# A change to a kernel

A Trainium2 kernel in Tile. Each change is traced through the code before it is run; then its result is given, and at the end why.

## The inputs

From the reference program:

~~~python
D_MODEL = 1024
BATCH = 1
SEQ = 512
DEPTH = 2
GRID_W = 64
CTX_LEN = 256
ROPE_THETA = 10000.0
NORM_EPS = 1e-6
NEG = -1e30
BRANCH_WIDTH = D_MODEL // 2
N_BRANCH = 3
A_HEAD = 64
A_HEADS = BRANCH_WIDTH // A_HEAD
A_DECAY_LORA = 64
A_ICLR_LORA = 64
A_GN_EPS = 64e-5
A_SHIFT_COLS = 3 * BRANCH_WIDTH + 2 * A_DECAY_LORA + 2 * A_ICLR_LORA
B_HEADS = 8
B_NOPE = 64
B_ROPE = 32
B_QK = B_NOPE + B_ROPE
B_V = BRANCH_WIDTH // B_HEADS
B_Q_LORA = 256
B_KV_LORA = 128
B_PROJ_COLS = B_Q_LORA + B_KV_LORA + B_ROPE
Q_BLOCK = 128
C_HEAD = 64
C_HEADS = BRANCH_WIDTH // C_HEAD
C_KV_HEADS = 2
C_GROUP = C_HEADS // C_KV_HEADS
C_KV_WIDTH = C_KV_HEADS * C_HEAD
C_PROJ_COLS = BRANCH_WIDTH + 2 * C_KV_WIDTH
WINDOW = 128
W_BLOCK = 128
N_IN = IN_CUTS[-1] + N_BRANCH * D_MODEL
kernel_name = "hybrid_rwkv7_mla_swa_diffusion_block"
_first_inputs = setup_inputs
_narrow_inputs = setup_inputs
~~~

The reference program's inputs, by name, type and shape:

~~~text
x: float32 [1, 512, 1024]
c: float32 [1, 1024]
ctx: float32 [1, 256, 1024]
c_ctx: float32 [1024]
ada_w: float32 [2, 1024, 3072]
ada_b: float32 [2, 3072]
norm_g: float32 [2, 1024]
w_in: float32 [2, 1024, 7584]
a_mu_prev: float32 [2, 1792]
a_mu_next: float32 [2, 1792]
a_w0: float32 [2, 2, 512]
a_w_up: float32 [2, 2, 64, 512]
a_a0: float32 [2, 2, 512]
a_a_up: float32 [2, 2, 64, 512]
a_k_k: float32 [2, 512]
a_k_a: float32 [2, 512]
a_r_k: float32 [2, 8, 64]
a_gn_g: float32 [2, 512]
a_gn_b: float32 [2, 512]
b_q_ln: float32 [2, 256]
b_kv_ln: float32 [2, 128]
b_w_uq: float32 [2, 256, 768]
b_w_ukv: float32 [2, 128, 1024]
b_qn_g: float32 [2, 96]
b_kn_g: float32 [2, 96]
c_qn_g: float32 [2, 64]
c_kn_g: float32 [2, 64]
c_sink: float32 [2, 8]
w_branch_out: float32 [2, 3, 512, 1024]
w_out: float32 [2, 1024, 1024]
~~~

## The kernel

This version passes the check below. Parts that the changes do not touch are left out, as marked.

~~~python
import math
from contextlib import ExitStack, contextmanager
from itertools import chain
import numpy as np
import concourse.bass as bass
import concourse.tile as tile
from concourse import mybir
F32 = mybir.dt.float32
F32R = mybir.dt.float32r
BF16 = mybir.dt.bfloat16
AF = mybir.ActivationFunctionType
ALU = mybir.AluOpType
# ... lines 13 to 16 left out
T, NC, NL = 768, 256, 512
CTX, LAT = (0, NC), (NC, NL)
# ... lines 19 to 28 left out
PC = {}
# ... lines 30 to 35 left out
FC = {"bq": (0, 96), "bk": (96, 96), "cq": (192, 64), "ck": (256, 64), "sink": (320, 8)}
# ... lines 37 to 44 left out
def build(tc, A, out, dbg=None):
# ... lines 46 to 48 left out
    es = ExitStack()
    cpool = es.enter_context(tc.tile_pool(name="const", bufs=1))
    wpool = es.enter_context(tc.tile_pool(name="wts", bufs=2))
    spool = es.enter_context(tc.tile_pool(name="stage", bufs=2))
    gps = es.enter_context(tc.tile_pool(name="gps", bufs=2, space=PSUM))
    rps = es.enter_context(tc.tile_pool(name="rps", bufs=2, space=PSUM))
    dpool = es.enter_context(tc.tile_pool(name="scr", bufs=1, space=DRAM))
    bands = {}
    @contextmanager
    def band(b):
        keep, mine = tc.cur_priority, bands.get(b, b * 1000000)
        tc.cur_priority = mine
        yield
        bands[b] = tc.cur_priority
        tc.cur_priority = keep
    def mark(label):
        if dbg is not None:
            dbg.append((label, nc.next_id()))
# ... lines 67 to 83 left out
    S.activation(sc2, c2, AF.Tanh, scale=0.5)
# ... lines 85 to 104 left out
    def split_w(src, shape, tag, bufs=2, pool=wpool, fbufs=4, eng=G):
        w32 = pool.tile(shape, F32, tag=tag + "f", name=tag + "f", bufs=fbufs)
        WD.dma_start(w32.rearrange("p a f -> p (a f)") if len(shape) > len(src.shape) else w32, src)
        wh = pool.tile(shape, F32R, tag=tag + "h", name=tag + "h", bufs=bufs)
# ... lines 109 to 113 left out
    def gemm(src, nk, xh, xl, segs, wide=False):
        ps = [(rps.tile([P, 512], F32, tag="c", name="gc", bufs=CB) if wide and n == 512 else
               gps.tile([P, 512], F32, tag="g", name="g", bufs=GB))[:, 0:n] for (s0, n) in segs]
        for k0 in range(0, nk, 4):
            with band(SERVE):
                wh, wl = split_w(src[:, k0:k0 + 4, :], [P, 4, P], "w")
            for (s0, n), p in zip(segs, ps):
                for k in range(k0, k0 + 4):
                    for a, (wt, xt) in enumerate(((wh, xh), (wh, xl), (wl, xh))):
# ... lines 123 to 125 left out
    def ada(l, pp, mod, parts, eng):
        o, w = PC["ada_b"]
        for q in parts:
            ps = gps.tile([4, 512], F32, tag="m", name="modps", bufs=1)
            for k in range(KT):
                with band(SERVE):
                    wh, wl = split_w(A["ada_w"][l, q, k], [P, 4, P], "w", eng=eng)
                for i, wt in enumerate((wh, wl)):
                    mm(ps, sc4[:, k, :], wt.rearrange("p a f -> p (a f)"), start=(k == 0 and i == 0),
                       stop=(k == KT - 1 and i == 1))
                yield
# ... lines 137 to 143 left out
    def params(l):
# ... lines 145 to 148 left out
        D = {n: pp[:, o:o + w] for n, (o, w) in PC.items()}
        der = cpool.tile([P, 14 + 8 + 8 + 4 + 4], F32, tag="der", name="der", bufs=2)
        c0 = der[:, 0:14]
        V.tensor_tensor(c0, D["mup"], D["mun"], ALU.add)
        V.tensor_scalar(c0, c0, -1.0, 1.0, ALU.mult, ALU.add)
        V.tensor_scalar(der[:, 14:22], D["w0"], 0.5, None, ALU.mult)
        V.tensor_scalar(der[:, 22:30], D["a0"], 0.5, None, ALU.mult)
        V.tensor_scalar(der[:, 30:34], D["ka"], 0.5, None, ALU.mult)
        V.tensor_scalar(der[:, 34:38], D["ka"], -0.5, 1.0, ALU.mult, ALU.add)
        D.update(c0=c0, w0h=der[:, 14:22], a0h=der[:, 22:30], ka1=der[:, 30:34], ka0=der[:, 34:38])
        F = {n: fp[:, o:o + w] for n, (o, w) in FC.items()}
        return pp, D, F
    def psum_bcast(cols, tag="r"):
        return rps.tile([P, cols], F32, tag=tag, name="pr", bufs=RB)
    def head(l, xs, D, mod, hh, hl):
        gs = cpool.tile([P, KT, 2], F32, tag="gs", name="gs", bufs=2)
        V.tensor_scalar(gs, mod[:, 8:16, :], 1.0, None, ALU.add)
        V.tensor_tensor(gs, gs, D["norm_g"].unsqueeze(2).to_broadcast([P, KT, 2]), ALU.mult)
        with tc.tile_pool(name="headp", bufs=2) as hp:
            acc = hp.tile([P, T], F32, name="acc", bufs=1)
            for k in range(KT):
                if k == 0:
                    S.activation(acc, xs[:, k, :], AF.Square)
                else:
                    sq = hp.tile([P, T], F32, tag="sq", name="sq")
                    S.activation(sq, xs[:, k, :], AF.Square)
                    V.tensor_tensor(acc, acc, sq, ALU.add)
            rs = hp.tile([P, T], F32, name="rs", bufs=1)
            for (s0, n) in (LAT, CTX):
                ps = psum_bcast(n)
                mm(ps, ones, acc[:, s0:s0 + n])
                S.activation(rs[:, s0:s0 + n], ps, AF.Ln, bias=b_eps, scale=1.0 / DM)
            S.activation(rs, rs, AF.Exp, scale=-0.5)
            for k in range(KT):
                t = hp.tile([P, T], F32, tag="ht", name="ht")
                for i, (s0, n) in enumerate((LAT, CTX)):
# ... lines 185 to 191 left out
    BOTH = (LAT, CTX)
    def nat(ap, d, s0, n, rows=ALL):
# ... lines 194 to 196 left out
    def nat3(ap, d, s0, n, rows=ALL):
        return nat(ap, d, s0, n, rows).rearrange("p (c t) -> p c t", t=64)
    def zphase(l, D, hh, hl, last, DL):
        W = A["w_in"][l]
        segs_r = (LAT,) if last else BOTH
        def shifted(j, dst, segs):
            c0, mp, mn = D["c0"][:, j:j + 1], D["mup"][:, j:j + 1], D["mun"][:, j:j + 1]
            for (s0, n), p in zip(segs, gemm(W[j], KT, hh, hl, segs, True)):
                S.activation(dst[:, s0:s0 + n], p, AF.Copy, scale=c0)
# ... lines 206 to 209 left out
        with tc.tile_pool(name="zp", bufs=1, reuse_waits="tile") as rp:
# ... lines 211 to 221 left out
            for p in range(4):
                def c1(n, j=p):
                    return D[n][:, j:j + 1]
# ... lines 225 to 232 left out
                S.activation(sq, kT, AF.Square, scale=c1("kk"))
# ... lines 234 to 238 left out
                S.activation(rs, rs, AF.Ln, scale=float(2.0 ** 20))
                S.activation(rs, rs, AF.Exp, bias=b_kk, scale=-0.5)
# ... lines 241 to 244 left out
                for d, src in enumerate((vT, vr)):
# ... lines 246 to 257 left out
                for d in range(2):
                    dr = slice(64 * d, 64 * d + 64)
                    th = tmp()
                    for (s0, n) in BOTH:
                        ps = psum_bcast(n)
                        mm(ps, wl_sb[dr, 0, :], twd[dr, s0:s0 + n])
                        S.activation(nat(th, d, s0, n), ps, AF.Tanh, bias=c1("w0h", 4 * d + p), scale=0.5)
# ... lines 265 to 270 left out
                    S.activation(Ep[:, :, 1:65], cum3, AF.Exp, scale=-DECAY)
                    V.tensor_copy(DL[:, :, 2 * p + d], Ep[:, :, 64])
                    Em = big("Em", [P, NCH, 64])
                    S.activation(Em, cum3, AF.Exp, scale=DECAY)
                    tha = tmp()
                    for (s0, n) in BOTH:
                        ps = psum_bcast(n)
                        mm(ps, wl_sb[dr, 1, :], adt[dr, s0:s0 + n])
                        S.activation(tha[:, s0:s0 + n], ps, AF.Tanh, bias=c1("a0h", 4 * d + p), scale=0.5)
# ... lines 280 to 309 left out
    def rwkv(l, D, last, DL, B):
        segs_r = (LAT,) if last else BOTH
        with tc.tile_pool(name="rw", bufs=1, reuse_waits="tile") as rp:
            yo = rp.tile([P, 4, T], F32, name="yo")
            st = {"seen": set(), "S": None}
            def prepare(g):
                t = {"TT": rp.tile([P, NS, 8, 64], F32, tag="TT", name="TT")}
                for h in range(2):
                    with band(B + 2):
                        t[h] = rwkv_scores(l, last, rp, g, h, t["TT"])
                    if h == 0:
                        yield
                with band(B + 2):
                    t["YB"] = rwkv_inverse(l, rp, g, t["TT"])
                yield t
            p = prepare(0)
            next(p)
            now = next(p)
            for g in range(NG):
                after = prepare(g + 1) if g + 1 < NG else iter([None, None])
                for s in range(NS):
                    with band(B + 1):
                        rwkv_step(l, last, g, s, yo, st, DL, rp, now[s // 2], now["YB"])
                    if s == NS // 2 - 1:
                        next(after)
                now = next(after)
            with band(B + 1):
                mark('rwO'+str(l))
                for p in range(4):
                    for (s0, n) in segs_r:
                        ro = rp.tile([P, 3, 512], F32, tag="BK", name="ro", bufs=2)
                        readout(l, D, ro, p, yo, s0, n)
    def readout(l, D, ro, p, yo, s0, n):
        def c1(n_):
            return D[n_][:, p:p + 1]
        bv, gt, sq = (ro[:, i, 0:n] for i in range(3))
# ... lines 346 to 354 left out
        S.activation(sq, ps, AF.Ln, bias=b_gn, scale=1.0 / 64)
        S.activation(sq, sq, AF.Exp, scale=-0.5)
# ... lines 357 to 360 left out
    def rwkv_scores(l, last, rp, g, h, TT):
        def big(name, shape, bufs=2):
            return rp.tile(shape, F32, tag=name, name=name, bufs=bufs)
        mark('rwD'+str(l))
# ... lines 365 to 383 left out
        mark('rwS'+str(l))
        TR = big("TR", [P, HS, 8, 2, 64])
        BKs = big("BKs", [P, HS, 2, 8, 64])
        for s in range(HS):
            has_r = i0 + s >= r0
            sT = HS * h + s
            for q in range(2):
                pds = slice(4 * q, 4 * q + 4)
                pss = [rps.tile([P, 4, P], F32, tag="r", name="scps", bufs=RB) for _ in range(2)]
                for j in range(4):
                    for par, rows in enumerate(halves):
# ... lines 395 to 399 left out
                for par, rows in enumerate(halves):
# ... lines 401 to 406 left out
            pss = [rps.tile([P, 8, 64], F32, tag="r", name="bkp", bufs=RB) for _ in range(2)]
            for pd in range(8):
                for par, rows in enumerate(halves):
# ... lines 410 to 413 left out
    def rwkv_inverse(l, rp, g, TT):
        mark('rwI'+str(l))
        half = [rp.tile([P, 2048], F32, tag="BK", name="inv", bufs=2) for _ in range(2)]
# ... lines 417 to 433 left out
        mark('rwL'+str(l))
# ... lines 435 to 454 left out
    def rwkv_step(l, last, g, s4, yo, st, DL, rp, parts, YB):
# ... lines 456 to 459 left out
        mark('rwC'+str(l))
        if True:
            i = g * NS + s4
            has_r = i >= r0
            if i == 0:
                for par, rows in enumerate(halves):
# ... lines 466 to 472 left out
            for pd in range(8):
                for par, rows in enumerate(halves):
# ... lines 475 to 484 left out
            if not last_step:
                Sp = rps.tile([P, 8, 64], F32, tag="c", name="Sp", bufs=CB)
                for pd in range(8):
                    for par, rows in enumerate(halves):
# ... lines 489 to 496 left out
            if has_r:
                Yp = rps.tile([P, 8, 64], F32, tag="r", name="Yp", bufs=RB)
                for pd in range(8):
                    if i > 0:
                        for par, rows in enumerate(halves):
                            mm(Yp[rows, pd, :], S0[rows, pd, :], AR[rows, 1, pd, s, :], start=(pd == 0),
                               stop=False, skip_group_check=True)
                for pd in range(8):
                    for par, rows in enumerate(halves):
# ... lines 506 to 515 left out
    def proj(l, hh, hl, j, dst, segs, kind):
        t = spool.tile([P, T], F32, tag="st", name="st", bufs=2)
        ps = gemm(A["w_in"][l][j], KT, hh, hl, segs)
        with band(SERVE):
            for (s0, n), p in zip(segs, ps):
                sl = slice(s0, s0 + n)
                if kind == "raw":
                    S.copy(t[:, sl], p)
                else:
                    S.activation(t[:, sl], p, AF.Tanh, scale=0.5)
                    if kind == "silu":
                        V.scalar_tensor_tensor(t[:, sl], t[:, sl], 1.0, p, ALU.add, ALU.mult)
            s0 = segs[-1][0]
            DMA.dma_start(dst[:, s0:T], t[:, s0:T])
    def gate_out(l, slot, y, segs):
        for (s0, n) in segs:
            g = spool.tile([P, 512], F32, tag="gt", name="gt", bufs=2)
# ... lines 533 to 538 stand in the diff
        q = w // 4
        t1 = ap.tile([P, nh * w], F32, tag="rp1", name="rp1", bufs=2)
        t2 = ap.tile([P, nh * w], F32, tag="rp2", name="rp2", bufs=2)
        a1 = t1[:, 0:nh * w].rearrange("p (h f) -> p h f", f=w)
        a2 = t2[:, 0:nh * w].rearrange("p (h a b i) -> p h a b i", h=nh, a=2, b=2)
        V.tensor_tensor(a1, x, cos.unsqueeze(1).to_broadcast([P, nh, w]), ALU.mult)
        x5 = x.rearrange("p h (a b i) -> p h a b i", a=2, b=2)
        s4 = sin.rearrange("p (a b i) -> p a b i", a=2, b=2)
        for b in range(2):
            V.tensor_tensor(a2[:, :, :, b, :], x5[:, :, :, 1 - b, :],
                            s4[:, :, b, :].unsqueeze(1).to_broadcast([P, nh, 2, q]), ALU.mult)
        V.tensor_tensor(x, a1, t2[:, 0:nh * w].rearrange("p (h f) -> p h f", f=w), ALU.add)
# ... lines 551 to 564 stand in the diff
            return gps.tile([P, 512], F32, tag="g", name="mps", bufs=GB)
        return rps.tile([P, 512], F32, tag="r", name="mps", bufs=RB)
    def row_max(ps, mx):
        V.tensor_reduce(mx, ps, AX.X, ALU.max)
    def max_rows(mx, r0, nt, row, out):
        rows = slice(r0, r0 + nt)
        ps = rps.tile([P, P], F32, tag="c", name="mxp", bufs=CB)
        mm(ps[rows], mx, ident)
        V.tensor_scalar(row[rows], ps[rows], -1.0, None, ALU.mult)
        V.tensor_tensor(out.rearrange("p (t q) -> p t q", q=P),
                        row[rows].bitcast(F32).unsqueeze(1).to_broadcast([nt, nt, P]),
                        ident[rows, rows].unsqueeze(2).to_broadcast([nt, nt, P]), ALU.mult)
    def probs(ap, st, n, scale, acc, first):
        hi = ap.tile([P, 512], F32R, tag="ph", name="ph", bufs=3)[:, 0:n]
        lo = ap.tile([P, 512], F32R, tag="pl", name="pl", bufs=3)[:, 0:n]
        e = acc if first else ap.tile([P, 512], F32, tag="pe", name="pe", bufs=3)[:, 0:n]
        S.activation(e, st, AF.Exp, scale=scale)
        S.copy(hi, e)
        V.tensor_tensor(lo, e, hi.bitcast(F32), ALU.subtract)
        if not first:
            G.tensor_tensor(acc, acc, e, ALU.add)
        return hi, lo
    def normalise(ap, yps, acc, n, y):
        h = n // 2
        tb = ap.tile([P, 256], F32, tag="tb", name="tb", bufs=2)[:, 0:h]
        lo, hi = slice(0, 64), slice(64, 128)
        S.copy(tb[lo], yps[hi, 0:h])
# ... lines 592 to 597 stand in the diff
        rec = ap.tile([P, 256], F32, tag="rec", name="rec", bufs=2)[:, 0:h]
        V.reciprocal(rec, sps)
        V.tensor_tensor(y[:, 0:h], tb[lo], rec[lo], ALU.mult)
        V.tensor_tensor(y[:, h:n], tb[hi], rec[hi], ALU.mult)
    def value_sums(n):
# ... lines 603 to 609 stand in the diff
        with tc.tile_pool(name="mla", bufs=1, reuse_waits="tile") as ap:
            qt = ap.tile([P, 6, 8, 96], F32, name="qt")
            kt = ap.tile([P, 6, 8, 96], F32, name="kt")
            vh = ap.tile([P, 6, 8, 2, 64], F32R, name="vh")
            with tc.tile_pool(name="mlap", bufs=1, reuse_waits="tile") as pp:
                krt = pp.tile([P, 6, 32], F32, name="krt")
                cqh = pp.tile([P, 3, T], F32R, name="cqh")
                cql = pp.tile([P, 3, T], F32R, name="cql")
                rawt = pp.tile([P, 3, T], F32, name="rawt")
                krr = pp.tile([32, T], F32, name="krr")
                DMA.dma_start(krr, zb_d[l][3][0:32, :])
                for j in (2, 0, 1):
# ... lines 622 to 627 left out
                for (j0, nj, g) in ((2, 1, "kvln"), (0, 2, "qln")):
                    segs = (LAT,) if (last and j0 == 0) else both
                    for (s0, n) in segs:
# ... lines 631 to 637 left out
                        S.activation(rs[:, 0:n], ps, AF.Ln, bias=b_eps, scale=1.0 / (nj * P))
                        S.activation(rs[:, 0:n], rs[:, 0:n], AF.Exp, scale=-0.5)
                        for j in range(nj):
                            V.scalar_tensor_tensor(rawt[:, j0 + j, sl], rawt[:, j0 + j, sl], D[g][:, j:j + 1],
                                                   rs[:, 0:n], ALU.mult, ALU.mult)
                            S.copy(cqh[:, j0 + j, sl], rawt[:, j0 + j, sl])
                            V.tensor_tensor(cql[:, j0 + j, sl], rawt[:, j0 + j, sl], cqh[:, j0 + j, sl].bitcast(F32),
                                            ALU.subtract)
                skr = pp.tile([P, 6], F32, name="skr")
                sq = pp.tile([P, 512], F32, tag="sqs", name="sqs", bufs=2)
                s3 = sq[:, 0:192].rearrange("p (t f) -> p t f", f=32)
                S.activation(s3, krt, AF.Square)
                V.tensor_reduce(skr, s3, AX.X, ALU.add)
# ... lines 651 to 657 stand in the diff
        hs = slice(4 * g, 4 * g + 4)
        ss = ap.tile([P, 2, 6, 4], F32, tag="ss", name="ss", bufs=2)
        for t in range(6):
            ts_ = slice(t * P, (t + 1) * P)
            if t >= tq0:
                ps = rps.tile([P, 384], F32, tag="r", name="qps", bufs=RB)
                n_ = 0
                for k in range(2):
                    for (a, w) in ((cqh, wqh), (cqh, wql), (cql, wqh)):
                        mm(ps, a[:, k, ts_], w[:, k * 384:(k + 1) * 384], start=(n_ == 0), stop=(n_ == 5))
                        n_ += 1
# ... lines 669 to 671 left out
                V.tensor_tensor(qt[:, t, hs], ps.rearrange("p (h f) -> p h f", f=96), bc_h(F["bq"], 4, 96), ALU.mult)
            ps = rps.tile([P, 512], F32, tag="c", name="kvps", bufs=CB)
            for n_, (a, w) in enumerate(((cqh, wkh), (cqh, wkl), (cql, wkh))):
                mm(ps, a[:, 2, ts_], w, start=(n_ == 0), stop=(n_ == 2))
# ... lines 676 to 679 left out
            V.tensor_tensor(kt[:, t, hs, 0:64], ps[:, 0:256].rearrange("p (h f) -> p h f", f=64),
                            bc_h(F["bk"][:, 0:64], 4, 64), ALU.mult)
            G.tensor_tensor(kt[:, t, hs, 64:96], krt[:, t:t + 1, :].to_broadcast([P, 4, 32]),
                            bc_h(F["bk"][:, 64:96], 4, 32), ALU.mult)
            v3 = ps[:, 256:512].rearrange("p (h f) -> p h f", f=64)
            S.copy(vh[:, t, hs, 0, :], v3)
            V.tensor_tensor(vh[:, t, hs, 1, :], v3, vh[:, t, hs, 0, :].bitcast(F32), ALU.subtract)
        if tq0:
            rsqrt_small(ap, ss[:, 0, tq0:6, :], 1.0 / 96)
            rsqrt_small(ap, ss[:, 1], 1.0 / 96)
        else:
            rsqrt_small(ap, ss, 1.0 / 96)
        cosb = C["cosb"].rearrange("p (t f) -> p t f", t=4)
        sinb = C["sinb"].rearrange("p (t f) -> p t f", t=4)
        for t in range(6):
            for i, x in enumerate((qt, kt)):
                if i == 0 and t < tq0:
                    continue
# ... lines 698 to 704 stand in the diff
        khs = [ap.tile([P, T], F32R, name=f"kh{i}") for i in range(2)]
# ... lines 706 to 712 stand in the diff
            ql = ap.tile([96, T], F32R, tag="ql", name="ql", bufs=2)
            for x, xh, xl, t0 in ((kt, kh, kl, 0), (qt, qh, ql, tq0)):
                for ta, tb in ((0, 2), (2, 6)):
                    if ta < t0:
                        continue
                    ps = rps.tile([96, (tb - ta) * P], F32, tag="c", name="trp", bufs=CB)
                    for t in range(ta, tb):
                        TE.transpose(ps[:, (t - ta) * P:(t - ta + 1) * P], x[:, t, hd, :], ident)
# ... lines 721 to 734 stand in the diff
            max_rows(mx[:, 0, tq0:6], 96, nt, row, qh[xr, tq0 * P:T])
            heads[hd] = kh, kl, qh, ql
        def attend(hd):
            kh, kl, qh, ql = heads[hd]
            par = hd % 2
            if par == 0:
                ys[hd // 2] = ap.tile([P, T], F32, tag="y", name="ymla", bufs=2)
            y = ys[hd // 2]
            acc = ap.tile([P, T], F32, tag="acc", name="acc", bufs=2)
            sums = {}
            def values(k, s0, n, hi, lo, nk):
                if k == 0:
                    sums[s0] = value_sums(n)
                for pt in (hi, lo):
# ... lines 749 to 755 stand in the diff
                now = []
                for (s0, n) in segs:
                    if k >= 2 and s0 == 0:
                        continue
                    sl = slice(s0, s0 + n)
                    st = rps.tile([P, 512], F32, tag="r", name="stp", bufs=RB)[:, 0:n]
                    mm(st, kh[0:xr.stop, ks], qh[0:xr.stop, sl], stop=False)
                    mm(st, kl[:, ks], qh[0:96, sl], start=False, stop=False)
                    mm(st, kh[0:96, ks], ql[:, sl], start=False)
                    now.append((k, s0, n) + probs(ap, st, n, scale, acc[:, sl], k == 0) + (6 if s0 else 2,))
                for a in late:
                    values(*a)
                late = now
                yield
# ... lines 770 to 778 stand in the diff
        with tc.tile_pool(name="gqa", bufs=1, reuse_waits="tile") as ap:
            KA = ap.tile([P, 2, T], F32R, name="KA")
            QA = ap.tile([P, 8, T], F32R, name="QA")
            KB = ap.tile([P, 2, 2, T], F32R, name="KB")
            QB = ap.tile([P, 8, T], F32R, name="QB")
            vh = ap.tile([P, 6, 2, 2, 64], F32R, name="vh")
            sink8 = ap.tile([P, 8], F32, name="sink8")
            V.tensor_scalar(sink8, F["sink"], 1.0 / scale, None, ALU.mult)
# ... lines 787 to 793 stand in the diff
        raw = ap.tile([P, 6, T], F32, name="raw")
        for j in (4, 5, 0, 1, 2, 3):
            s0 = NC if (last and j < 4) else 0
            DMA.dma_start(raw[:, j, s0:T], zb_d[l][4 + j][:, s0:T])
        qt = ap.tile([P, 6, 8, 64], F32, name="qt")
        kt = ap.tile([P, 6, 2, 64], F32, name="kt")
        ssq = ap.tile([P, 6, 8], F32, name="ssq")
        ssk = ap.tile([P, 6, 2], F32, name="ssk")
        for t in range(6):
            ts_ = slice(t * P, (t + 1) * P)
            if t >= tq0:
# ... lines 805 to 811 left out
                V.tensor_tensor(qt[:, t], p3, bc_h(F["cq"], 8, 64), ALU.mult)
# ... lines 813 to 820 left out
            V.tensor_tensor(kt[:, t], k3, bc_h(F["ck"], 2, 64), ALU.mult)
            S.copy(vh[:, t, :, 0, :], v3)
            V.tensor_tensor(vh[:, t, :, 1, :], v3, vh[:, t, :, 0, :].bitcast(F32), ALU.subtract)
        rsqrt_small(ap, ssq[:, tq0:6], 1.0 / 64)
# ... lines 825 to 827 left out
        for t in range(6):
            V.tensor_tensor(kt[:, t], kt[:, t], ssk[:, t, :].unsqueeze(2).to_broadcast([P, 2, 64]), ALU.mult)
            if t >= 2:
                rope(ap, t, kt[:, t], cosc[:, t - 2], sinc[:, t - 2], 2, 64)
            if t >= tq0:
                V.tensor_tensor(qt[:, t], qt[:, t], ssq[:, t, :].unsqueeze(2).to_broadcast([P, 8, 64]), ALU.mult)
                if t >= 2:
                    rope(ap, t, qt[:, t], cosc[:, t - 2], sinc[:, t - 2], 8, 64)
        for ta, tb in ((0, 2), (2, 6)):
            sl = slice(ta * P, tb * P)
            ps = rps.tile([P, (tb - ta) * P], F32, tag="r", name="ktp", bufs=RB)
            for t in range(ta, tb):
                TE.transpose(ps[:, (t - ta) * P:(t - ta + 1) * P], kt[:, t].rearrange("p h f -> p (h f)"), ident)
            for kv in range(2):
                src = ps[64 * kv:64 * kv + 64]
                S.copy(KA[0:64, kv, sl], src)
                for par, rows in enumerate((slice(64, 128), slice(0, 64))):
                    S.copy(KB[rows, par, kv, sl], src)
                own = slice(64 * kv, 64 * kv + 64)
                for par, rows in enumerate((slice(0, 64), slice(64, 128))):
                    V.tensor_tensor(KB[rows, par, kv, sl], src, KB[own, 1 - kv, kv, sl].bitcast(F32), ALU.subtract)
            if ta < tq0:
                continue
            for pr in range(4):
                ps = rps.tile([P, (tb - ta) * P], F32, tag="r", name="qtp", bufs=RB)
                for t in range(ta, tb):
                    TE.transpose(ps[:, (t - ta) * P:(t - ta + 1) * P],
                                 qt[:, t, 2 * pr:2 * pr + 2, :].rearrange("p h f -> p (h f)"), ident)
                for par in range(2):
                    own = slice(64 * par, 64 * par + 64)
                    oth = slice(64 - 64 * par, 128 - 64 * par)
                    S.copy(QB[own, 2 * pr + par, sl], ps[own])
# ... lines 860 to 870 stand in the diff
            for t in range(tq0, 6):
                keys = [k for k in (t - 1, t, t + 1) if 2 <= k < 6] if t >= 2 else []
                qs = slice(t * P, (t + 1) * P)
                for i, (k0, n) in enumerate([(0, 256)] + ([(keys[0] * P, len(keys) * P)] if keys else [])):
                    b = max_tile(last)[:, 0:n]
                    edges = [((k - keys[0]) * P, 1 if k < t else 2) for k in keys if k != t] if i else []
                    mm(b, QA[0:64, hd, qs], KA[0:64, kv, k0:k0 + n], stop=not edges, skip_group_check=bool(edges))
                    for e, (o_, w) in enumerate(edges):
# ... lines 879 to 885 stand in the diff
            row = ap.tile([P, P], F32R, tag="row", name="row", bufs=2)
            max_rows(mx[:, 0, tq0:6], 64, nt, row, QA[xr, hd, tq0 * P:T])
            er = ap.tile([P, P], F32, tag="er", name="er", bufs=2)
            S.activation(er[xr], row[xr].bitcast(F32), AF.Exp, bias=F["sink"][xr, hd:hd + 1], scale=scale)
            es = ap.tile([P, T], F32, tag="es", name="es", bufs=2)
            G.tensor_tensor(es[xr, tq0 * P:T].rearrange("p (t q) -> p t q", q=P),
                            er[xr].unsqueeze(1).to_broadcast([nt, nt, P]),
                            ident[xr, xr].unsqueeze(2).to_broadcast([nt, nt, P]), ALU.mult)
            sinks[hd] = es
        def attend(hd):
            kv, par = hd // 4, hd % 2
            if par == 0:
                ys[hd // 2] = ap.tile([P, T], F32, tag="y", name="ygqa", bufs=2)
            y = ys[hd // 2]
            acc = ap.tile([P, T], F32, tag="acc", name="acc", bufs=2)
            sums = {}
            def values(k, g0, s0, n, hi, lo, nk):
                if k == 0:
                    sums[g0] = value_sums(n)
                o = sums[g0][:, s0 - g0:s0 - g0 + n]
                for pt in (hi, lo):
                    mm(o, vh[:, k, kv].rearrange("p s f -> p (s f)"), pt, start=(k == 0 and pt is hi),
                       stop=(k == nk - 1 and pt is lo), skip_group_check=True)
# ... lines 909 to 915 stand in the diff
                now = []
                for (g0, n) in segs:
                    if k >= 2 and g0 == 0:
                        continue
                    s0, s1 = (g0, g0 + n) if k < 2 else (max(2, k - 1) * P, min(6, k + 2) * P)
                    n = s1 - s0
                    st = rps.tile([P, 512], F32, tag="r", name="stp", bufs=RB)[:, 0:n]
                    edges = [(t * P - s0, 1 if t < k else 2) for t in range(s0 // P, s1 // P) if t != k] if k >= 2 else []
                    mm(st, KA[0:xr.stop, kv, ks], QA[0:xr.stop, hd, s0:s1], stop=False, skip_group_check=bool(edges))
                    mm(st, KB[:, par, kv, ks], QB[:, hd, s0:s1], start=False, stop=not edges,
                       skip_group_check=bool(edges))
                    for e, (o_, w) in enumerate(edges):
                        mm(st[:, o_:o_ + P], win[:, 0], win[:, w], start=False, stop=(e == len(edges) - 1),
                           skip_group_check=True)
                    now.append((k, g0, s0, n) + probs(ap, st, n, scale, acc[:, s0:s1], k == 0) + (6 if g0 else 2,))
                for a in late:
                    values(*a)
                late = now
                yield
# ... lines 935 to 942 stand in the diff
        with band(SERVE):
            for j in range(4):
                for (s0, n) in segs:
                    sl = slice(s0, s0 + n)
                    yt = tp.tile([P, 512], F32, tag="ygt", name="ygt", bufs=2)
                    DMA.dma_start(yt[:, 0:n], yg_d[l][4 * n_ + j][:, sl])
# ... lines 949 to 954 stand in the diff
                    th = tp.tile([P, 512], F32, tag="zt", name="zt", bufs=3)[:, 0:n]
                    DMA.dma_start(th, th_zg[l][8 * n_ + j][:, s0:s0 + n])
                    V.scalar_tensor_tensor(th, th, 1.0, p_, ALU.add, ALU.mult)
                    put(j, s0, n, th)
    def early(l, n_, tp, segs):
        def put(j, s0, n, t):
            if n_:
                m0 = tp.tile([P, 512], F32, tag="m0", name="m0", bufs=2)[:, 0:n]
# ... lines 963 to 969 stand in the diff
            gh = tp.tile([P, 24, 2], F32, name="gh")
            V.tensor_scalar(gh, mod, 0.5, None, ALU.mult)
            mh = tp.tile([P, KT, T], F32R, name="mh")
            ml = tp.tile([P, KT, T], F32R, name="ml")
            def put(j, s0, n, t):
                sl = slice(s0, s0 + n)
                m0 = tp.tile([P, 512], F32, tag="m0", name="m0", bufs=3)[:, 0:n]
                DMA.dma_start(m0, m_d[l][j][:, sl])
# ... lines 978 to 984 stand in the diff
                for (s0, n), p_ in zip(segs, ps):
                    sl = slice(s0, s0 + n)
                    xo = tp.tile([P, 512], F32, tag="zt", name="xo", bufs=3)
                    DMA.dma_start(xo[:, 0:n], xsrc[:, j, sl])
                    i = 0 if s0 == LAT[0] else 1
                    dst = xs[:, j, sl] if not last else xo[:, 0:n]
                    V.scalar_tensor_tensor(dst, p_, gh[:, 16 + j, i:i + 1], xo[:, 0:n], ALU.mult, ALU.add)
                    if last:
                        DMA.dma_start(out[:, j, :], dst)
                    else:
                        DMA.dma_start(x_d[:, j, sl], dst)
    xctx = ExitStack()
    xp = xctx.enter_context(tc.tile_pool(name="xs", bufs=1, side="right"))
# ... lines 998 to 1001 left out
    mark('ada0')
    mods = [cpool.tile([P, 24, 2], F32, name=f"mod{l}") for l in range(2)]
    for _ in ada(0, pars[0][0], mods[0], range(4), V):
        pass
    side = chain(ada(0, pars[0][0], mods[0], range(4, 6), G), ada(1, pars[1][0], mods[1], range(6), G))
    for l in range(2):
        last = l == 1
        mod = mods[l]
        pp, D, F = pars[l]
        segs = (LAT,) if last else BOTH
        B = 10 * l
        hctx = ExitStack()
        hpool = hctx.enter_context(tc.tile_pool(name="h", bufs=1))
# ... lines 1015 to 1017 left out
        def fill(j, dst, sg, kind):
            proj(l, hh, hl, j, dst, sg, kind)
            for _ in zip(range(3), side):
                pass
        with band(B):
            mark(f'head{l}')
            head(l, xs, D, mod, hh, hl)
            xctx.close()
            mark(f'zph{l}')
            zphase(l, D, hh, hl, last, DL)
        with band(B + 4):
            for j in range(3):
                mark(f'zb{l}')
                fill(T_CQ + j, zb_d[l][j], (LAT,) if last and j < 2 else BOTH, "raw")
            mark(f'zb{l}')
            fill(T_KR, zb_d[l][3], BOTH, "raw")
            for j in range(4):
                mark(f'gA{l}')
                fill(T_GA + j, g_d[l][j], segs, "silu")
        rwkv(l, D, last, DL, B)
        with band(B + 4):
            for j in range(4):
                mark(f'gB{l}')
                fill(T_GB + j, g_d[l][4 + j], segs, "silu")
        with band(B + 4):
            for j in range(6):
                mark(f'zc{l}')
                fill(T_ZC + j, zb_d[l][4 + j], (LAT,) if last and j < 4 else BOTH, "raw")
            for j in range(4):
                mark(f'gC{l}')
                fill(T_GC + j, g_d[l][8 + j], segs, "silu")
        def gates():
            with band(B + 4):
# ... lines 1051 to 1071 stand in the diff
                xp = xctx.enter_context(tc.tile_pool(name="xs", bufs=1, side="right"))
                xs = xp.tile([P, KT, T], F32, name="xs")
            mark(f'tail{l}')
            tail(l, mod, last, xs)
    es.close()
def constants():
    f = np.float32
    cst = np.zeros((P, NCST), f)
    def put(n, a):
        o, w = CC[n]
        cst[:, o:o + w] = a
    i = np.arange(P)
    blk = (i[:, None] // 64 == i[None, :] // 64).astype(f)
    put("ident", np.eye(P, dtype=f))
    put("bones", blk)
    put("ones", 1.0)
    put("center", np.eye(P, dtype=f) - blk / f(64))
    j = np.arange(64)
    put("ms", ((i % 64)[:, None] < j[None, :]).astype(f))
    put("mi", ((i % 64)[:, None] <= j[None, :]).astype(f))
    put("sum4", (np.arange(2)[None, :] == i[:, None] % 2).astype(f))
# ... lines 1093 to 1095 left out
    for rot, c, s in ((32, "cosb", "sinb"), (64, "cosc", "sinc")):
# ... lines 1097 to 1102 left out
        for n, t in ((c, ct), (s, st)):
            put(n, t.reshape(4, P, rot).transpose(1, 0, 2).reshape(P, -1))
# ... lines 1105 to 1151 left out
~~~

## The check

Each version is built for the chip and then run in the instruction-level simulator with its race detector on. The run must end, and the outputs must be finite and agree with the reference within bounds. A version can fail by a data race, a semaphore race, a deadlock, NaN or inf, wrong values, a read of memory that it has not written, or a refusal by the build. The simulator fills memory that was never written with NaN and refuses most reads of bytes that still belong to an earlier tile. Tile gives a tile its slot at its first write; tiles of one tag take their slots in the order in which the code first writes them, while other ready work may be reordered; a deadlock over slots is found when the kernel is built.

## Change 1, to the kernel above

~~~diff
--- before.py
+++ after.py
@@ -533,6 +533,9 @@
             DMA.dma_start(g[:, 0:n], g_d[l][slot][:, s0:s0 + n])
             V.scalar_tensor_tensor(g[:, 0:n], g[:, 0:n], 0.5, y[:, s0:s0 + n], ALU.mult, ALU.mult)
             DMA.dma_start(yg_d[l][slot][:, s0:s0 + n], g[:, 0:n])
+    def gated(*a):
+        gate_out(*a)
+        yield
     def bc_h(ap, nh, w):
         return ap.unsqueeze(1).to_broadcast([P, nh, w])
     def rope(ap, tt, x, cos, sin, nh, w):
@@ -551,14 +554,24 @@
     def rsqrt_small(ap, x, scale):
         S.activation(x, x, AF.Ln, bias=b_eps, scale=scale)
         S.activation(x, x, AF.Exp, scale=-0.5)
-    def turns(n, prepare, attend):
+    def turns(n, prepare, attend, later, filler):
         for _ in prepare(0):
             pass
         for hd in range(n):
             ahead = prepare(hd + 1) if hd + 1 < n else iter(())
-            for _ in attend(hd):
+            for i, _ in enumerate(attend(hd)):
                 next(ahead, None)
+                if i == 1:
+                    for x in later:
+                        for _ in x:
+                            pass
+                    later.clear()
+                if i == 3:
+                    next(filler, None)
             for _ in ahead:
+                pass
+        for x in later:
+            for _ in x:
                 pass
     def max_tile(last):
         if last:
@@ -592,6 +605,7 @@
         S.copy(tb[hi], yps[lo, h:n])
         V.tensor_tensor(tb[lo], tb[lo], yps[lo, 0:h], ALU.add)
         V.tensor_tensor(tb[hi], tb[hi], yps[hi, h:n], ALU.add)
+        yield
         sps = rps.tile([P, 256], F32, tag="c", name="sps", bufs=CB)[:, 0:h]
         mm(sps[lo], ones[:, 0:64], acc[:, 0:h])
         mm(sps[hi], ones[:, 0:64], acc[:, h:n])
@@ -603,7 +617,7 @@
         if n == 512:
             return gps.tile([P, 512], F32, tag="m", name="yps", bufs=1)
         return rps.tile([P, 512], F32, tag="c", name="ypc", bufs=CB)[:, 0:n]
-    def mla(l, D, F, last):
+    def mla(l, D, F, last, filler):
         both = (LAT, CTX)
         scale = 96 ** -0.5
         tq0 = 2 if last else 0
@@ -651,7 +665,7 @@
                 for g in range(2):
                     mla_project(l, F, pp, g, cqh, cql, krt, skr, qt, kt, vh, tq0)
             with tc.tile_pool(name="mlah", bufs=1, reuse_waits="tile") as hp:
-                mla_heads(l, last, hp, qt, kt, vh, scale, tq0)
+                mla_heads(l, last, hp, qt, kt, vh, scale, tq0, filler)
     def mla_project(l, F, ap, g, cqh, cql, krt, skr, qt, kt, vh, tq0):
         wqh, wql = split_w(A["w_uq"][l, g].rearrange("p k f -> p (k f)"), [P, 768], "wu", 1, ap, 1)
         wkh, wkl = split_w(A["w_ukv"][l, g], [P, 512], "wk", 1, ap, 1)
@@ -698,7 +712,7 @@
                 V.tensor_tensor(x[:, t, hs], x[:, t, hs], ss[:, i, t, :].unsqueeze(2).to_broadcast([P, 4, 96]), ALU.mult)
                 if t >= 2:
                     rope(ap, t, x[:, t, hs, 64:96], cosb[:, t - 2], sinb[:, t - 2], 4, 32)
-    def mla_heads(l, last, ap, qt, kt, vh, scale, tq0):
+    def mla_heads(l, last, ap, qt, kt, vh, scale, tq0, filler):
         nt = 6 - tq0
         xr = slice(96, 96 + nt)
         segs = (LAT,) if last else (LAT, CTX)
@@ -706,7 +720,7 @@
         qhs = [ap.tile([P, T], F32R, name=f"qh{i}") for i in range(2)]
         for kh in khs:
             S.copy(kh[xr, :], ones[xr, 0:1].to_broadcast([nt, T]))
-        heads, ys = {}, {}
+        heads, ys, later = {}, {}, []
         def prepare(hd):
             kh, qh = khs[hd % 2], qhs[hd % 2]
             kl = ap.tile([96, T], F32R, tag="kl", name="kl", bufs=2)
@@ -721,14 +735,14 @@
                     sl = slice(ta * P, tb * P)
                     S.copy(xh[0:96, sl], ps)
                     V.tensor_tensor(xl[:, sl], ps, xh[0:96, sl].bitcast(F32), ALU.subtract)
-                yield
+            yield
             mx = ap.tile([P, 2, 6], F32, tag="mx", name="mx", bufs=2)
             for t in range(tq0, 6):
                 for i, (k0, n) in enumerate(((0, 384), (384, 384)) if t >= 2 else ((0, 256),)):
                     b = max_tile(last)[:, 0:n]
                     mm(b, qh[0:96, t * P:(t + 1) * P], kh[0:96, k0:k0 + n])
                     row_max(b, mx[:, i, t:t + 1])
-                if t != 0:
+                if t in (3, 5):
                     yield
             V.tensor_tensor(mx[:, 0, 2:6], mx[:, 0, 2:6], mx[:, 1, 2:6], ALU.max)
             row = ap.tile([P, P], F32R, tag="row", name="row", bufs=2)
@@ -749,7 +763,8 @@
                     mm(sums[s0], vh[:, k, hd].rearrange("p s f -> p (s f)"), pt, start=(k == 0 and pt is hi),
                        stop=(k == nk - 1 and pt is lo))
                 if k == nk - 1:
-                    normalise(ap, sums[s0], acc[:, s0:s0 + n], n, y[64 * par:64 * par + 64, s0:s0 + n])
+                    later.append(normalise(ap, sums[s0], acc[:, s0:s0 + n], n, y[64 * par:64 * par + 64, s0:s0 + n]))
+                    next(later[-1])
             late = []
             for k in range(6):
                 ks = slice(k * P, (k + 1) * P)
@@ -770,9 +785,9 @@
             for a in late:
                 values(*a)
             if par:
-                gate_out(l, 4 + hd // 2, y, segs)
-        turns(8, prepare, attend)
-    def gqa(l, D, F, last):
+                later.append(gated(l, 4 + hd // 2, y, segs))
+        turns(8, prepare, attend, later, filler)
+    def gqa(l, D, F, last, filler):
         both = (LAT, CTX)
         scale = 64 ** -0.5
         tq0 = 2 if last else 0
@@ -787,7 +802,7 @@
             with tc.tile_pool(name="gqap", bufs=1, reuse_waits="tile") as pp:
                 gqa_prepare(l, F, last, pp, KA, KB, QA, QB, vh, tq0)
             with tc.tile_pool(name="gqah", bufs=1, reuse_waits="tile") as hp:
-                gqa_heads(l, F, last, hp, KA, KB, QA, QB, vh, sink8, scale, tq0)
+                gqa_heads(l, F, last, hp, KA, KB, QA, QB, vh, sink8, scale, tq0, filler)
     def gqa_prepare(l, F, last, ap, KA, KB, QA, QB, vh, tq0):
         for kv in range(2):
             S.copy(KA[64:64 + 6 - tq0, kv], ones[64:64 + 6 - tq0, 0:1].to_broadcast([6 - tq0, T]))
@@ -860,11 +875,11 @@
                     S.copy(QA[0:64, 2 * pr + par, sl], ps[own])
                     V.tensor_tensor(QB[oth, 2 * pr + par, sl], ps[own], QB[own, 2 * pr + par, sl].bitcast(F32),
                                     ALU.subtract)
-    def gqa_heads(l, F, last, ap, KA, KB, QA, QB, vh, sink8, scale, tq0):
+    def gqa_heads(l, F, last, ap, KA, KB, QA, QB, vh, sink8, scale, tq0, filler):
         nt = 6 - tq0
         xr = slice(64, 64 + nt)
         segs = (LAT,) if last else (LAT, CTX)
-        ys, sinks = {}, {}
+        ys, sinks, later = {}, {}, []
         def prepare(hd):
             kv = hd // 4
             mx = ap.tile([P, 2, 6], F32, tag="mx", name="mx", bufs=2)
@@ -879,7 +894,7 @@
                         mm(b[:, o_:o_ + P], win[:, 0], win[:, w], start=False, stop=(e == len(edges) - 1),
                            skip_group_check=True)
                     row_max(b, mx[:, i, t:t + 1])
-                if t != 0:
+                if t in (3, 5):
                     yield
             V.tensor_tensor(mx[:, 0, 2:6], mx[:, 0, 2:6], mx[:, 1, 2:6], ALU.max)
             V.tensor_scalar(mx[:, 0, tq0:6], mx[:, 0, tq0:6], sink8[:, hd:hd + 1], None, ALU.max)
@@ -909,7 +924,8 @@
                 if k == nk - 1:
                     g1 = NC if g0 == 0 else T
                     G.tensor_tensor(acc[xr, g0:g1], acc[xr, g0:g1], sinks[hd][xr, g0:g1], ALU.add)
-                    normalise(ap, sums[g0], acc[:, g0:g1], g1 - g0, y[64 * par:64 * par + 64, g0:g1])
+                    later.append(normalise(ap, sums[g0], acc[:, g0:g1], g1 - g0, y[64 * par:64 * par + 64, g0:g1]))
+                    next(later[-1])
             late = []
             for k in range(6):
                 ks = slice(k * P, (k + 1) * P)
@@ -935,8 +951,8 @@
             for a in late:
                 values(*a)
             if par:
-                gate_out(l, 8 + hd // 2, y, segs)
-        turns(8, prepare, attend)
+                later.append(gated(l, 8 + hd // 2, y, segs))
+        turns(8, prepare, attend, later, filler)
     def branch(l, n_, tp, segs, wide, put):
         yh = tp.tile([P, 4, T], F32R, tag="yh", name="yh", bufs=1)
         yl = tp.tile([P, 4, T], F32R, tag="yl", name="yl", bufs=1)
@@ -949,6 +965,7 @@
                     S.copy(yh[:, j, sl], yt[:, 0:n])
                     G.tensor_tensor(yl[:, j, sl], yt[:, 0:n], yh[:, j, sl].bitcast(F32), ALU.subtract)
         for j in range(8):
+            yield
             ps = gemm(A["w_bo"][l, n_, j], 4, yh, yl, segs, wide)
             with band(SERVE):
                 for (s0, n), p_ in zip(segs, ps):
@@ -963,7 +980,7 @@
                 DMA.dma_start(m0, m_d[l][j][:, s0:s0 + n])
                 G.tensor_tensor(t, t, m0, ALU.add)
             DMA.dma_start(m_d[l][j][:, s0:s0 + n], t)
-        branch(l, n_, tp, segs, False, put)
+        return branch(l, n_, tp, segs, False, put)
     def tail(l, mod, last, xs):
         segs = (LAT,) if last else (LAT, CTX)
         with tc.tile_pool(name="tailp", bufs=1, reuse_waits="tile") as tp:
@@ -978,7 +995,8 @@
                 V.tensor_tensor(t, t, m0, ALU.add)
                 S.copy(mh[:, j, sl], t)
                 V.tensor_tensor(ml[:, j, sl], t, mh[:, j, sl].bitcast(F32), ALU.subtract)
-            branch(l, 2, tp, segs, True, put)
+            for _ in branch(l, 2, tp, segs, True, put):
+                pass
             xsrc = A["xT"] if l == 0 else x_d
             for j in range(8):
                 ps = gemm(A["w_out"][l, j], 8, mh, ml, segs, True)
@@ -1051,21 +1069,44 @@
                 for j in range(24):
                     mark(f'zg{l}')
                     fill(T_ZG + j, th_zg[l][j], segs, "tanh")
+        bctx = ExitStack()
+        def later(n_):
+            g = early(l, n_, bp, segs)
+            with band(B + 4):
+                next(g)
+            for _ in range(8):
+                yield
+                with band(B + 4):
+                    mark(f'bo{l}')
+                    next(g, None)
+        def merge_pool():
+            hctx.close()
+            return bctx.enter_context(tc.tile_pool(name="bo", bufs=1, reuse_waits="tile"))
+        fillers = [iter(()), iter(())]
         if last:
             gates()
+            bp = merge_pool()
+            fillers = [later(0), later(1)]
         with band(B + 3):
             mark(f'mla{l}')
-            mla(l, D, F, last)
+            mla(l, D, F, last, fillers[0])
             mark(f'gqa{l}')
-            gqa(l, D, F, last)
+            if last:
+                for _ in fillers[0]:
+                    pass
+                for _ in range(9):
+                    next(fillers[1], None)
+            gqa(l, D, F, last, fillers[1])
         if not last:
             gates()
-        hctx.close()
-        with band(B + 4):
-            with tc.tile_pool(name="bo", bufs=1, reuse_waits="tile") as bp:
-                for n_ in range(2):
-                    mark(f'bo{l}')
-                    early(l, n_, bp, segs)
+            bp = merge_pool()
+            for n_ in range(2):
+                for _ in later(n_):
+                    pass
+        else:
+            for _ in chain(*fillers):
+                pass
+        bctx.close()
         with band(B + 5):
             if not last:
                 xctx = ExitStack()
~~~

### Trace

1. Inventory, in diff order.
- `gated(*a)` wraps `gate_out` as a generator: spool tag "gt", DRAM `yg_d`.
- `turns` gains `later` and `filler`. It flushes `later` at i == 1, steps `filler` at i == 3, and flushes again after the last head.
- `normalise` gets a `yield` between the PSUM-to-`tb` copies and the `sps` part (rps tag "c").
- `mla`, `mla_heads`, `gqa` and `gqa_heads` pass `filler` through, and `mla_heads` and `gqa_heads` hold a list `later`.
- `prepare` yields less often: once after both transposes in mla, then at t in (3, 5).
- `attend` appends the normalise generators and steps each once. Odd heads append `gated`.
- `branch` yields before each gemm, `early` returns the generator, and `tail` drains it.
- The layer loop: pool "bo" opens before mla when `last`. `later(0)` and `later(1)` become fillers.

2. Is deferred work run exactly once, in order? `attend` yields for k = 0..5, so i = 0..5.
- Head 0: `later` is empty at i == 1.
- In layer 0, `values` for k=1 runs inside k=2 and appends the CTX normalise. The LAT one is appended after the k loop.
- Head 1, i == 1: both second halves run, then `later.clear()`.
- Head 1 appends CTX, LAT and `gated`, in that order. Head 2, i == 1, runs them in that order, so `gate_out` reads `y` after both heads' halves are written.
- Head 7's entries go through the final `for x in later`, still inside the pool's `with`.
- Arguments such as `sums[s0]`, `acc[:, s0:s0 + n]` and the `y` slice are evaluated at the append, so no late binding occurs. All accounted for.

3. Is yps (gps "m", bufs=1) overwritten before it is read? The next head's first write comes from `values` for k=0, run inside k=1, which is before the flush at i == 1. The reads of `yps` all stand before the new `yield`: `S.copy(tb[lo], yps[hi, 0:h])`, `S.copy(tb[hi], ...)` and the two adds. `next(later[-1])` emits them at once. Besides the constant `ones`, the second half touches only `tb`, `acc`, `sps`, `rec` and `y`. Bank "m" is therefore released before the next head, closed by `next(later[-1])`.

4. Do the slots of the longer-lived tiles suffice?
- `tb`, bufs=2: layer 0 holds CTX(hd) from k=2 and LAT(hd) from the end. Both retire at i == 1 of hd+1, and CTX(hd+1) is first written at k=2. That makes two live, two slots.
- `acc`, bufs=2: acc(hd) is read by the flush in hd+1. acc(hd+2) is first written at k=0 of hd+2, after that flush.
- `y`, bufs=2: the y of heads 0-1 ends at head 2, i == 1. The y of heads 2-3 is first written in the flush at head 3, and that of heads 4-5 at head 5.
- gqa's `G.tensor_tensor(acc[xr, g0:g1], ...)` with the sinks still stands before the append, so `mm(sps[lo], ones[:, 0:64], acc[:, 0:h])` sees the sink added.

5. Does tag "c" (CB banks, its value in a left-out line) deadlock? In layer 0 `ypc` lives from the values of k=0 (trip k=1) to the copies in trip k=2. The flush at i == 1 then puts two `sps` tiles in between, each released by its `V.reciprocal` before the next is needed. So at most two "c" tiles are live. The old code already wrote mla's second `trp` transposes at i == 1 with `ypc` live, so CB is likely at least 2. `trp` now finishes at i == 0. `mxp` follows in the fourth `next(ahead)`, at i == 3, after `ypc` is free.

6. Could "ph" close a cycle with the new deferral? In layer 0, trips k=0 and k=1 write four `ph` tiles on 3 slots, so the fourth depends on `values(k=0)` being scheduled ahead of it. That needs yps(hd), hence the copies of yps(hd-1) into tb(hd-1, LAT), hence the release of tb(hd-2, LAT). That release comes from the flush at i == 1 of hd-1, whose `sps` follows ypc(hd-1). The chain only runs to earlier heads; none of it waits on hd's fourth `ph`.

7. Does `prepare` still finish before its head? It has three yields in mla and two in gqa, against six `next(ahead, None)` calls, and `for _ in ahead` drains any rest. `heads[hd]` and `sinks[hd]` are set before the next `attend`. kh/qh of parity (hd+1)%2 were last read by head hd-1, whose matmuls are all emitted; the deferred parts do not read them. Tags kl and ql have 2 slots for heads hd and hd+1. Nothing is lost.

8. Count the fillers in layer 1. `later(0)`, first `next` (head 0, i == 3): `early`, the loads of yh and yl, then g stops before j=0; yield. The second `next` does j=0; heads 1..7 cover j=0..6. After mla, `for _ in fillers[0]` does j=7. `later(1)` is then driven by 9 nexts: one load plus j=0..7, ending in StopIteration, which the default absorbs. gqa thus gets an exhausted filler, and the final `chain` adds nothing.

9. Are the filler's inputs written? n_=0 reads `yg_d[l][0..3]`, the rwkv outputs emitted before; `th_zg` comes from `gates()`, which runs first when `last`. n_=1 reads `yg_d[l][4..7]`: mla's last `gated` runs in the final flush of `turns`, inside `mla(...)`, before the nine nexts. It also reads `m_d` after n_=0's j=7. Single-slot `yh` and `yl` are rewritten only once n_=0 is drained. `bp` is assigned before the first `next`.

10. Does the filler collide over "g" banks or bands? With `wide` False, the gemm takes one gps "g" tile, and `max_tile(last)` takes "g" too. Each gemm is emitted and evacuated within one `next`, so no "g" tile stays open across a yield, and its inputs do not depend on later max tiles. No `yield` stands inside a `with band(...)`: in `branch` it precedes the gemm, and in `later` it stands outside. `cur_priority` is therefore restored each time.

11. Space and pool nesting. In layer 1, "bo" now replaces "h" under mla and gqa. bo holds yh 12 + yl 12 + ygt 4 + zt 6 + m0 4 = 38 KiB per partition. The lines that allocate in h are left out, but hh and hl as F32R [P, 8, T] would be 48 KiB. The sum shrinks. `hctx.close()` comes after `gates()`, the last reader of hh, and bctx closes after the mla and gqa pools, so stack order holds. Layer 0 opens bo at the same point as before.

12. Operands: the moved instructions keep their engines and operands. GpSimd gets no PSUM operand: in `branch` it works on `yt` and `yl`, and in `put` on `t` and `m0`. The Trainium skill's PSUM page has `first_mm` clear bits over one whole bank per quadrant; two live tiles here never share a bank, so interleaving a gemm group with `sums` clears nothing of it.

13. Weighing: no step ended in a failure. The riskiest new access is the second half of `normalise` reading `acc` and `tb` in the next head. It is closed by bufs=2 together with the flush at i == 1, before the values of k=1 in trip k=2. What remains is the scheduler's handling of slots in tag "c". The forecast is a pass.

Verdict before the run: it passes the check (chance of passing: 85 in 100).

### Result

The version passed the check.

## Why change 1 passed

A near version deadlocked:

~~~text
DeadlockException: Deadlock detected!
Tile yh_21579 (needed by I-21583, InstTensorCopy from kernel.py::965) is waiting for a slot of tag 'yh' (without tag= or offset=, a tile's tag is its name) of pool 'bo' (bufs=1); all of that tag's slots are held by yh_20397.
Tile m0_21671 (needed by I-21672, InstDMACopy from kernel.py::980) is waiting for a slot of tag 'm0' (without tag= or offset=, a tile's tag is its name) of pool 'bo' (bufs=2); all of that tag's slots are held by m0_21619, m0_21645.
[cut]
~~~

From that version to this one:

~~~diff
--- before.py
+++ after.py
@@ -1093,4 +1093,6 @@
             mark(f'gqa{l}')
             if last:
+                for _ in fillers[0]:
+                    pass
                 for _ in range(9):
                     next(fillers[1], None)
~~~

Branch 0 takes nine steps: one that loads `yh` and `yl`, then j=0 to 7. In layer 1 `mla` has eight heads and each gives one `next(filler, None)` at `i == 3`, so branch 0 stops after j=6. The added `for _ in fillers[0]: pass` issues j=7 before the nine `next(fillers[1], None)` begin.

The near version lacks those two lines. Branch 1 is therefore written whole before branch 0's j=7, which comes only in `for _ in chain(*fillers)` after `gqa`. Pool "bo" has one slot for `yh`. The message shows `yh_21579`, needed by I-21583, waiting for `yh_20397`, likely branch 0's tile, which j=7 must still read. That `m0_21671` waits behind two held `m0` tiles fits branch 1's loads running ahead while their adds wait for gemms that need the new `yh`. Likely j=7 in turn stands behind branch 1's tiles in shared tags such as "g" or "zt", since tiles of a tag are first written in code order; the cut message does not print that link.

The rule comes from the check's text and the message. The near order would also load `m_d[l][7]` for branch 1 before branch 0 stores it; not run.

On a chip. No chip run of this version is shown, and a pass in the simulator leaves that open.

The trace in hindsight. The forecast was right. Step 8 decided it: eight heads give the load and j=0 to 6, and `for _ in fillers[0]` "does j=7". Step 9 drew the consequence: `yh` and `yl` "are rewritten only once n_=0 is drained". The near version's run confirms that this order matters. Step 13 ranked the second half of `normalise` as the riskiest access, while the near version's fault lay in the filler order. Step 5 bounded the unprinted `CB` only from the old code, and step 11 assumed the shapes of hh and hl; the pass shows that the banks and the space suffice in the build and simulator, not what those values are.

To carry over. When a generator used as filler is advanced a fixed number of times and a second one reuses its single-slot tiles, count the first one's steps against the calls, and check that its last reader is issued before the second one's first write.
